# A change to a kernel

A Trainium2 kernel in raw Bass. Each change is traced through the code before it is run; then its result is given, and at the end why.

## The inputs

From the reference program:

~~~python
D_MODEL = 1024
BATCH = 1
SEQ = 512
DEPTH = 2
N_MIXERS = 2
N_REC_LAYERS = (DEPTH + 1) // 2
N_ATT_LAYERS = DEPTH // 2
EPS = 1e-6
D_RNN = D_MODEL
RG_BLOCKS = 4
RG_BW = D_RNN // RG_BLOCKS
CONV_W = 4
RG_C = 8.0
H_ATT = 16
D_QK = 64
D_V = 64
D_LAT = 128
H_IDX = 8
D_IDX = 64
TOPK_MAX = 256
Q_BLOCK = 128
ATT_SCALE = D_QK ** -0.5
IDX_W_SCALE = (H_IDX ** -0.5) * (D_IDX ** -0.5)
ATT_IN_SPLITS = [H_ATT * D_QK,
                 H_ATT * D_QK + D_LAT,
                 H_ATT * D_QK + D_LAT + H_IDX * D_IDX,
                 H_ATT * D_QK + D_LAT + H_IDX * D_IDX + D_IDX]
ATT_IN_DIM = ATT_IN_SPLITS[-1] + H_IDX
NUM_BUCKETS = 32
MAX_DISTANCE = 128
MAX_EXACT = NUM_BUCKETS // 2
D_FF = 4 * D_MODEL
DEPTH_2 = 1
GLA_HEADS = 4
GLA_KEY_DIM = D_MODEL // 2
GLA_VALUE_DIM = D_MODEL
GLA_HEAD_K = GLA_KEY_DIM // GLA_HEADS
GLA_HEAD_V = GLA_VALUE_DIM // GLA_HEADS
GATE_RANK = 16
GATE_NORMALIZER = 16.0
CHUNK = 64
POOL_GROUPS = 4
POOL_WIDTH = D_MODEL // 2
def setup_inputs(seed=0):
    out = dict(first_inputs(seed))
    for name, value in second_inputs(seed + 1).items():
        if name != "x":
            out[name + "_2"] = value
    return out
def setup_inputs(seed=0):
    import zlib
    import numpy as np
    out = dict(_drawn_inputs(seed))
    spreads = {}
    factors = {'rec_b_a': 8.0,
     'rec_b_x': 8.0,
     'att_kv_norm_g': 8.0,
     'rel_bias': 2.812,
     'b_decay_fwd_2': 4.916,
     'b_decay_bwd_2': 4.915,
     'gla_norm_2': 3.555,
     'pool_scale_2': 2.723,
     'norm_ffn_2': 2.672}
    for name, (base, spread) in spreads.items():
        noise = np.random.default_rng([zlib.crc32(name.encode()), seed]).standard_normal(out[name].shape)
        drawn = base * np.exp(spread * noise) if base else spread * noise
        out[name] = __import__('jax').numpy.asarray(drawn.astype(out[name].dtype))
    for name, factor in factors.items():
        out[name] = (out[name] * factor).astype(out[name].dtype)
    return out
~~~

## The kernel

This version passes the check below. Parts that the changes do not touch are left out, as marked.

~~~python
import concourse.bass as bass
from concourse import mybir
from contextlib import ExitStack
import numpy as np
F = mybir.dt.float32
R = mybir.dt.float32r
BF = mybir.dt.bfloat16
U32 = mybir.dt.uint32
ALU = mybir.AluOpType
ACT = mybir.ActivationFunctionType
KB = 1024
S = 512
# ... lines 13 to 16 left out
    def add(self, *labels):
        for label in labels:
            assert label not in self.slot, label
            self.slot[label] = len(self.slot)
# ... lines 21 to 23 left out
    def bank(self, label):
        return self.banks[self.place(label)[0]]
# ... lines 26 to 28 left out
    def full(self, label):
        b, k = self.place(label)
        return self.filled[b], k + 1
    def free(self, label):
        b, k = self.place(label)
        return self.emptied[b], k + 1
    def put(self, label):
        return self.filled[self.place(label)[0]], 1
    def take(self, label):
        return self.emptied[self.place(label)[0]], 1
class Steps:
    def __init__(self, sem):
        self.sem, self.n = sem, 0
    def inc(self):
        self.n += 1
        return self.sem, 1
    def now(self):
        return self.sem, self.n
# ... lines 47 to 57 left out
def program(nc, I, out, scratch):
    ctx = ExitStack()
    def sem(name):
        return ctx.enter_context(nc.semaphore(name))
# ... lines 62 to 73 left out
    X = at("X", o_x, [128, 8, S])
    Ahi = at("Ahi", o_ahi, [128, 8, S], R)
    Alo = at("Alo", o_alo, [128, 8, S], R)
    stage = [at("stage", o_stage + i * 8 * KB, [128, 8, 256]) for i in range(2)]
    whi = [at("whi", o_whi + i * 8 * KB, [128, 8, 256], R) for i in range(2)]
    wlo = [at("wlo", o_wlo + i * 8 * KB, [128, 8, 256], R) for i in range(2)]
# ... lines 80 to 90 left out
    def pool(name, kb, shape, dt=F):
        return at(name, o_pool + kb * KB, shape, dt)
    def f32(ap):
        return ap.bitcast(F)
    ident = const("ident", [128, 128])
    identb = const("identb", [128, 128], BF)
    ones = const("ones", [128, 128])
    onesc = const("onesc", [128, 1])
    epsc = const("epsc", [128, 1])
    cols = const("cols", [128, 153])
    maskf = const("maskf", [128, 128])
    maskb = const("maskb", [128, 128])
    half = const("half", [128, 16])
# ... lines 104 to 111 left out
    ring = Ring(banks[:6], [sem(f"s_full{i}") for i in range(6)], [sem(f"s_free{i}") for i in range(6)])
# ... lines 113 to 126 left out
    units, u_of, u_end, on_pool = [], {}, {}, set()
# ... lines 128 to 130 left out
        u_of[label] = len(units)
# ... lines 132 to 137 left out
    ain, wo = I["att_w_in"][0, :, :], I["att_w_o"][0, :, :]
# ... lines 139 to 166 left out
    for label, n0 in ((("Q", 0), Q0), (("K", 0), K0), (("V", 0), V0), (("V", 1), V0 + 256), (("Q", 1), Q0 + 256), (("R", 0), R0),
                      (("K", 1), K0 + 256), (("R", 1), R0 + 256), (("GA", 0), GA0), (("V", 2), V0 + 512), (("R", 2), R0 + 512),
                      (("GA", 1), GA0 + 256), (("V", 3), V0 + 768), (("R", 3), R0 + 768), (("GA", 2), GA0 + 512), (("GA", 3), GA0 + 768)):
# ... lines 170 to 175 left out
    for g in range(3):
        if g < 2:
            plan_ffn(g + 1)
# ... lines 179 to 185 stand in the diff
        loaded[u % 2] += 16 * len(pieces)
        t_load.append(loaded[u % 2])
# ... lines 188 to 198 left out
    def ring_mlp(l):
        blocks(("up", l, 0), 8, [("root", l)])
        for g in range(4):
# ... lines 202 to 208 stand in the diff
        ring.add(*[("ga", n, g, j) for g in range(2) for j in range(2)])
        u_end["ga", n // 2 * 2] = ("ga", n, 1, 1)
    blocks(("gate",), 8)
# ... lines 212 to 219 left out
    for m in range(8):
# ... lines 221 to 223 left out
        u_end["q", m // 2] = ("q", m)
# ... lines 225 to 237 stand in the diff
    ring_mlp(1)
# ... lines 239 to 286 left out
    blocks(("fd", 2), 6)
# ... lines 288 to 305 stand in the diff
    s_mix, s_yh, s_yl = sem("s_mix"), sem("s_yh"), sem("s_yl")
# ... lines 307 to 309 left out
    s_kkd, s_csq, s_c = (sem(n) for n in ("s_kkd", "s_csq", "s_c"))
# ... lines 311 to 317 stand in the diff
    s_std, s_var, s_x2, s_sz = sem("s_std"), sem("s_var"), sem("s_x2"), sem("s_sz")
# ... lines 319 to 323 left out
    s_ft, s_fgate, s_fu = sem("s_ft"), sem("s_fgate"), sem("s_fu")
# ... lines 325 to 331 stand in the diff
    XC = pool("XC", 0, [128, 8, S])
# ... lines 333 to 335 left out
    TR = pool("TR", 64, [128, 8, S])
    U = pool("U", 32, [128, 8, S])
    YSh, YSl = pool("YSh", 16, [128, 8, S], R), pool("YSl", 32, [128, 8, S], R)
    tmp = [pool("tmp", 80 + 2 * i, [128, S]) for i in range(6)]
# ... lines 340 to 353 left out
    pT = [pool("pT", 98 + 2 * i, [128, 4, 128]) for i in range(4)]
# ... lines 355 to 363 left out
    stat = pool("stat", 93.75, [128, 8, 4])
# ... lines 365 to 397 left out
    tiles = [(j, h) for j in range(4) for h in range(16)]
# ... lines 399 to 413 left out
    def scored(dot):
        j, h = dot
# ... lines 416 to 421 stand in the diff
        j = tiles[i][0]
        return (pt[i % 8] if j else pt0[i % 8])[:, 0:(j + 1) * 128]
    def x_there(k):
        return s_xin[k if k < 2 else k // 2 + 1], 16
    def whole(u):
        return max(k.stop for k, _, _ in units[u]), max(n.stop for _, n, _ in units[u])
    def sync_program(e):
# ... lines 429 to 449 left out
        load_x(4, 6, 2)
# ... lines 451 to 456 stand in the diff
        for j in range(4):
# ... lines 458 to 463 left out
    def gpsimd_program(e):
        def lo(u):
            s = u % 2
            nk, n = whole(u)
            e.wait_ge(s_hi, u + 1)
            e.tensor_tensor(lo_of(u)[:, 0:nk, 0:n], stage[s][:, 0:nk, 0:n], f32(hi_of(u)[:, 0:nk, 0:n]), ALU.subtract).then_inc(s_lo[s], 1)
        def square(fill, m, ready):
            n = SQ[fill] + m
            e.wait_ge(*ready)
            if m == 0:
                e.tensor_tensor(sqa[:, :], X[:, m, :], X[:, m, :], ALU.mult).then_inc(s_sq, 1)
            else:
                e.wait_ge(s_sq, n)
                e.tensor_tensor(sqt[:, :], X[:, m, :], X[:, m, :], ALU.mult).then_inc(s_pstep, 1)
                pstep[0] += 1
                e.wait_ge(s_pstep, pstep[0])
                e.tensor_tensor(sqa[:, :], sqa[:, :], sqt[:, :], ALU.add).then_inc(s_sq, 1)
# ... lines 481 to 483 left out
        e.memset(ones[:, :], 1.0).then_inc(s_const, 1)
        e.memset(onesc[:, :], 1.0).then_inc(s_const, 1)
        e.memset(epsc[:, :], 1e-6).then_inc(s_const, 1)
        e.wait_ge(s_const, CONST["ident0"])
        e.affine_select(out=ident[:, :], in_=ident[:, :], compare_op=ALU.not_equal, fill=1.0, base=0,
                        pattern=[[-1, 128]], channel_multiplier=1).then_inc(s_const, 1)
# ... lines 490 to 501 stand in the diff
            return e.affine_select(out=view, in_=view, compare_op=op, fill=0.0, base=first,
                                   pattern=[[step, view.shape[1]]], channel_multiplier=mult)
        e.wait_ge(s_const, CONST["maskf0"])
        keep(maskf[:, :], ALU.is_ge, -1, 1, 0).then_inc(s_const, 1)
        e.wait_ge(s_const, CONST["maskf1"])
        keep(maskf[:, 64:128], ALU.is_ge, 1, 0, -64).then_inc(s_const, 1)
# ... lines 508 to 576 left out
        lo(53)
# ... lines 578 to 583 stand in the diff
        e.wait_ge(s_osl, 8)
        for m in range(8):
            square("mlp1", m, ring.free(("wo", m)))
# ... lines 587 to 639 left out
    def tensor_program(e):
        def begin(label):
            sem_, n = ring.before(label)
            if n:
                e.wait_ge(sem_, n)
            return ring.bank(label)
        def take_unit(label):
            u = u_of[label]
            e.wait_ge(s_lo[u % 2], u // 2 + 1)
            return u
        def three(ps, hi, lo, rh, rl, first, last):
            e.matmul(ps, hi, rh, start=first, stop=False)
            e.matmul(ps, hi, rl, start=False, stop=False)
            return e.matmul(ps, lo, rh, start=False, stop=last)
        def product(label, s, c0_, hi, lo, nk=8, k0=0, ka=0, width=128, ready=None, n0=0):
            ps = begin(label)
            for k in range(nk):
                if ready is not None:
                    e.wait_ge(ready, n0 + ka + k + 1)
                i = three(ps[0:width, :], hi_of(s)[:, k0 + k, c0_:c0_ + width], lo_of(s)[:, k0 + k, c0_:c0_ + width],
                          hi[:, ka + k, :], lo[:, ka + k, :], k == 0, k == nk - 1)
            i.then_inc(*ring.put(label))
        def gemm(name, n, hi, lo, ready, n0, nk=8, hook=None, first=0):
            for m in range(first, first + n):
                if m % 2 == 0:
                    s = take_unit((*name, m // 2))
                product((*name, m), s, m % 2 * 128, hi, lo, nk=nk, ready=ready if m == first else None, n0=n0)
                if m == 1 and hook:
                    hook()
        def transposes(label, parts, ident_=ident):
# ... lines 670 to 673 left out
        def root(label, fill):
            ps = begin(label)
            e.wait_ge(s_sq, SQ[fill] + 8)
            e.matmul(ps[:, :], ones[:, :], sqa[:, :], start=True, stop=True).then_inc(*ring.put(label))
        e.wait_ge(s_const, CONST["ident"])
        def turn_identity(n):
# ... lines 680 to 685 stand in the diff
                e.wait_ge(s_lo_a, k // 2 + 1)
            else:
                take_unit(("xr", 0))
            e.wait_ge(s_alo, k + 1)
            for m in range(2):
                i = three(first[m][:, :], whi[0][:, k, m * 128:(m + 1) * 128], wlo[0][:, k, m * 128:(m + 1) * 128], Ahi[:, k, :], Alo[:, k, :], k == 0, k == 7)
                if k == 7:
# ... lines 693 to 701 stand in the diff
            for g in range(2):
                for j in range(2):
# ... lines 704 to 710 stand in the diff
                ps = ring.bank(("ro", m)) if half else begin(("ro", m))
                for k in range(4 * half, 4 * half + 4):
                    if m == 0:
                        e.wait_ge(s_yl, k + 1)
                    i = three(ps[:, :], hi_of(s)[:, k, m % 2 * 128:m % 2 * 128 + 128], lo_of(s)[:, k, m % 2 * 128:m % 2 * 128 + 128],
# ... lines 716 to 722 stand in the diff
                if g < 3:
                    gemm(("up", l, g + 1), 8, Ahi, Alo, None, 0)
                gemm(("dn", l, g), 8, Hhi[g % 2], Hlo[g % 2], s_hlo, 32 * l + 8 * g)
# ... lines 726 to 733 left out
        ps = begin("wit")
# ... lines 735 to 738 left out
        ps = begin("cn")
        e.wait_ge(s_csq, 1)
        e.matmul(ps[:, :], ones[:, :], cvar[:, :], start=True, stop=True).then_inc(*ring.put("cn"))
        def dots_of(group):
            for label in group:
                _, j, h = label
# ... lines 745 to 772 left out
        for c in range(8):
            ps = begin(("K", c))
            e.matmul(ps[:, :], ukT[:, c, :], cT[:, :], start=True, stop=True).then_inc(*ring.put(("K", c)))
        def values_of(j, i):
            ps = begin(("val", j, i))
            if j == 0 and i == 0:
# ... lines 779 to 790 stand in the diff
                if j == 0:
# ... lines 792 to 802 stand in the diff
            g, c = t // 4, t % 4
            if t % 4 == 0 and g >= 2:
                e.wait_ge(s_osl, g - 1)
# ... lines 806 to 809 left out
# ... lines 810 to 816 stand in the diff
            if m % 2 == 0 and half == 0:
                take_unit(("wo", m // 2))
            s = u_of["wo", m // 2]
            ps = ring.bank(("wo", m)) if half else begin(("wo", m))
            for k in range(4 * half, 4 * half + 4):
                i = three(ps[:, :], hi_of(s)[:, k, m % 2 * 128:m % 2 * 128 + 128], lo_of(s)[:, k, m % 2 * 128:m % 2 * 128 + 128],
# ... lines 823 to 847 stand in the diff
        gemm(("wo",), 4, OSh, OSl, None, 0, first=4)
        mlp(1)
        s = take_unit("lr")
# ... lines 851 to 853 left out
        ps = begin("ss")
        e.wait_ge(s_tsp, 14)
        e.matmul(ps[:, :], ones[:, :], sqa[:, :], start=True, stop=True).then_inc(*ring.put("ss"))
        ps = begin("ss2")
# ... lines 858 to 862 left out
        ps = begin("rt")
# ... lines 864 to 991 left out
        def last_product(m, half):
            label, s, cols = ("fd", 2, m), u_of["fd", 2, 3], slice(256 * half, 256 * half + 256)
# ... lines 994 to 1035 left out
        for j in (2, 3):
            turn_y(7, j).then_inc(*ring.put(("y", 1, j)))
    def scalar_program(e):
        st = Steps(s_act)
        def hi(u):
# ... lines 1041 to 1047 stand in the diff
            e.activation(Ahi[:, m, :], X[:, m, :], ACT.Identity, scale=gc).then_inc(s_ahi, 1)
        def std_of(label, n):
            e.wait_ge(*ring.full(label))
            e.activation(std[:, :], ring.bank(label)[:, :], ACT.Sqrt, bias=epsc[:, 0:1], scale=1.0 / n).then_inc(*ring.take(label))
# ... lines 1052 to 1070 left out
        first_weights(3, s_w[0], s_hi)
# ... lines 1072 to 1082 stand in the diff
        e.activation(spl[:, 16:24], c1("lam", 0, 8), ACT.Abs).then_inc(s_spl, 1)
        e.wait_ge(s_spl, 1)
# ... lines 1085 to 1110 stand in the diff
            e.wait_ge(*ring.free(("ga", c // 2, 0, c % 2)))
            if c > 1:
                e.wait_ge(s_w1, c - 1)
            e.activation(tmp[2 + c % 2][:, :], TR[:, c, :], ACT.Tanh, bias=spl[:, 8 + c:9 + c], scale=spl[:, 8 + c:9 + c]).then_inc(s_dec, 1)
            e.wait_ge(s_dec, 2 * c + 1)
            e.activation(TR[:, c, :], TR[:, c, :], ACT.Exp, bias=spl[:, c:c + 1], scale=spl[:, c:c + 1]).then_inc(s_dec, 1)
        def gelu(m):
            e.wait_ge(*ring.free(("gate", m)))
            e.activation(G[:, m, :], G[:, m, :], ACT.Gelu_apprx_tanh).then_inc(s_gelu, 1)
        def y_high(c):
# ... lines 1121 to 1137 stand in the diff
        gelu(0)
        gelu(1)
        gelu(2)
        hi(9)
        for step, c in ((y_high, 0), (gelu, 3), (y_high, 1), (gelu, 4), (y_high, 2)):
            step(c)
        hi(10)
# ... lines 1145 to 1154 stand in the diff
                if m == 4:
                    e.wait_ge(*ring.full(("ro", 5)))
# ... lines 1157 to 1193 left out
        def weighted(group):
            for label in group:
                _, j, h = label
# ... lines 1197 to 1231 left out
        def exponent(i):
            j, h = tiles[i]
            p = p_of(i)
            e.wait_ge(*ring.free(("s", i)))
            e.activation(p, p, ACT.Exp, bias=stat[:, i % 8, 0:1], scale=-1.0, accum_out=stat[:, i % 8, 1:2]).then_inc(s_exp, 1)
# ... lines 1237 to 1263 stand in the diff
            if what == "e":
                e.wait_ge(*ring.free(("wo", m)))
# ... lines 1266 to 1360 left out
        for h in range(4):
# ... lines 1362 to 1371 left out
                gate_tanh(h - 1)
# ... lines 1373 to 1387 stand in the diff
                copy_v(h + 1)
# ... lines 1389 to 1391 left out
        for what, m in product_order(8):
# ... lines 1393 to 1409 left out
        for what, m in product_order(4):
# ... lines 1411 to 1414 left out
        for what, m in product_order(8):
# ... lines 1416 to 1455 left out
        def scaled_y(n, m, half):
            cols = slice(256 * half, 256 * half + 256)
# ... lines 1458 to 1474 left out
    def vector_program(e):
        st = Steps(s_dve)
        def lo(u):
            if u in on_pool:
                return
            s = u % 2
            nk, n = whole(u)
            e.wait_ge(s_hi, u + 1)
            e.tensor_tensor(lo_of(u)[:, 0:nk, 0:n], stage[s][:, 0:nk, 0:n], f32(hi_of(u)[:, 0:nk, 0:n]), ALU.subtract).then_inc(s_lo[s], 1)
# ... lines 1484 to 1492 left out
        def root(label, fill):
            e.wait_ge(*ring.free(label))
            e.reciprocal(rstd[:, :], std[:, :]).then_inc(s_rstd, 1)
            e.wait_ge(s_rstd, RSTD[fill])
# ... lines 1497 to 1516 left out
        e.wait_ge(s_hi_b, 1)
# ... lines 1518 to 1528 stand in the diff
        def shifted(m):
# ... lines 1530 to 1533 left out
        for m in range(8):
# ... lines 1535 to 1550 left out
            e.wait_ge(*ring.free(("xr", m)))
            e.wait_ge(s_tap, m + 1)
            for k in range(1, 4):
                i = e.scalar_tensor_tensor(x, p[:, k:k + S], c1("convw", 8 * k + m), x, ALU.mult, ALU.add)
# ... lines 1555 to 1562 stand in the diff
            for c in blocks_:
                e.wait_ge(*ring.free(("ga", c // 2, 1, c % 2)))
                e.scalar_tensor_tensor(XC[:, c, :], tmp[c % 2][:, :], 1.0, XC[:, c, :], ALU.add, ALU.mult).then_inc(s_v, 1)
        def bound(*blocks_):
            for c in blocks_:
                e.wait_ge(s_dec, 2 * c + 2)
                e.tensor_tensor(tmp[4][:, :], TR[:, c, :], TR[:, c, :], ALU.mult).then_inc(s_a2, 1)
                e.wait_ge(s_a2, c + 1)
                e.scalar_tensor_tensor(U[:, c, :], tmp[4][:, :], 1.0, tmp[2 + c % 2][:, :], ALU.add, ALU.mult).then_inc(s_w1, 1)
                e.wait_ge(s_w1, c + 1)
# ... lines 1573 to 1584 left out
        def y_low(*blocks_):
            for c in blocks_:
                e.wait_ge(s_yh, c + 1)
                e.tensor_tensor(YSl[:, c, :], XC[:, c, :], f32(YSh[:, c, :]), ALU.subtract).then_inc(s_yl, 1)
# ... lines 1589 to 1607 stand in the diff
        mix(0)
# ... lines 1609 to 1629 left out
        lo(11)
# ... lines 1631 to 1641 stand in the diff
                e.wait_ge(*ring.free(("ro", m)))
                scaled_lo("mlp0", m, c1("mlp0", m))
# ... lines 1644 to 1702 left out
        def rounds():
            for j in (1, 2, 3):
# ... lines 1705 to 1707 left out
                for i in range(16):
# ... lines 1709 to 1714 stand in the diff
        search = rounds()
        for m in range(8):
            scale_out(QT[:, m, :], ("q", m))
# ... lines 1718 to 1724 stand in the diff
            nk = (j + 1) * 128
            p, s4, label = p_of(i), stat[:, i % 8, :], ("s", i)
# ... lines 1727 to 1733 left out
            e.tensor_tensor_reduce(out=p, in0=ring.bank(label)[:, 0:nk], in1=GB[:, h, 127 + 128 * j::-1], scale=-1.0, scalar=3.0e38,
                                   op0=ALU.add, op1=ALU.min, accum_out=s4[:, 0:1]).then_inc(*ring.take(label))
        def over_sum(i):
            e.wait_ge(s_exp, i + 1)
# ... lines 1738 to 1745 stand in the diff
            e.wait_ge(s_osh, g + 1)
            e.tensor_tensor(OSl[:, c0_:c0_ + 4, rows], banks[6 + g % 2][:, :].rearrange("p (c q) -> p c q", c=4), f32(OSh[:, c0_:c0_ + 4, rows]),
                            ALU.subtract).then_inc(s_osl, 1)
        def copy_values(j):
# ... lines 1750 to 1776 stand in the diff
                lo(u_of["wo", m] + 1)
            if what == "e":
                add_x(("wo", m), m)
                e.wait_ge(*ring.free(("wo", m)))
# ... lines 1781 to 1895 left out
        for h in range(4):
# ... lines 1897 to 1920 left out
# ... lines 1921 to 1929 stand in the diff
# ... lines 1930 to 1936 left out
        for what, m in product_order(8):
# ... lines 1938 to 1947 left out
        for what, m in product_order(4):
# ... lines 1949 to 1984 left out
        for what, m in product_order(4):
# ... lines 1986 to 1990 left out
        for what, m in product_order(8):
# ... lines 1992 to 2029 left out
        def last_x(n, m, half):
            cols = slice(256 * half, 256 * half + 256)
# ... lines 2032 to 2060 left out
_INS = ["rec_w_in", "rec_w_a", "rec_w_x", "rec_w_out", "att_w_in", "att_w_uk", "att_w_uv", "att_w_o", "rel_bias", "mlp_w_up", "mlp_w_down",
        "w_in_2", "w_decay_up_fwd_2", "w_decay_up_bwd_2", "w_branch_gla_2", "w_pool_group_2", "w_out_2", "w_ffn_in_2", "w_ffn_out_2"]
def tables():
# ... lines 2064 to 2067 left out
    onehot = (np.arange(32)[:, None] == bucket[None, :]).astype(np.float32)
# ... lines 2069 to 2074 left out
def kernel(**inputs):
# ... lines 2076 to 2080 left out
    arrays, args = {}, {}
# ... lines 2082 to 2088 stand in the diff
    out = nc.dram_tensor("out", (1, 512, 1024), _mybir.dt.float32, kind="ExternalOutput").ap()
# ... lines 2090 to 2093 left out
~~~

## The check

Each version is built for the chip and then run in the instruction-level simulator with its race detector on. The run must end, and the outputs must be finite and agree with the reference within bounds. A version can fail by a data race, a semaphore race, a deadlock, NaN or inf, wrong values, a read of memory that it has not written, or a refusal by the build. The simulator fills memory that was never written with NaN and refuses most reads of bytes that still belong to an earlier tile.

## Change 1, to the kernel above

~~~diff
--- before.py
+++ after.py
@@ -179,7 +179,7 @@
         panels(("fd", g), fout, 0, 1024, *FG[g])
     s_w = [sem("s_load0"), sem("s_load1")]
     s_load_a, s_load_b = [sem(f"s_load_a{i}") for i in range(3)], sem("s_load_b")
-    s_hi_a, s_lo_a, s_hi_b, s_lo_b = (sem(n) for n in ("s_hi_a", "s_lo_a", "s_hi_b", "s_lo_b"))
+    s_hi_a, s_lo_a, s_hi_b, s_lo_b, s_hi_c, s_lo_c = (sem(n) for n in ("s_hi_a", "s_lo_a", "s_hi_b", "s_lo_b", "s_hi_c", "s_lo_c"))
     s_hi, s_lo = sem("s_hi"), [sem("s_lo0"), sem("s_lo1")]
     loaded, t_load = [0, 0], []
     for u, pieces in enumerate(units):
@@ -202,7 +202,7 @@
             if g < 3:
                 blocks(("up", l, g + 1), 8)
             blocks(("dn", l, g), 8)
-    ring.add(("xr", 0), ("xr", 1), ("xr", 2), "root_x", *[("xr", m) for m in range(3, 8)])
+    ring.add(("xr", 0), ("xr", 1), ("xr", 2), ("xr", 3), "root_x", *[("xr", m) for m in range(4, 8)])
     for m in range(4):
         u_end["xr", m] = ("xr", 2 * m + 1)
     for n in range(4):
@@ -225,13 +225,16 @@
         if m == 3:
             ring.add(("uk", 0), ("uk", 1))
     ring.add(*[("K", c) for c in range(8)])
-    for t in range(34):
-        if t < 32:
-            ring.add(("s", 2 * t), ("s", 2 * t + 1))
+    for t in range(24):
+        ring.add(("s", 2 * t), ("s", 2 * t + 1))
         if t < 8:
             ring.add(("val", t // 2, t % 2))
         if t >= 2:
-            ring.add(("t", 2 * t - 4), *([("wo", 0)] if t == 33 else []), ("t", 2 * t - 3))
+            ring.add(("t", 2 * t - 4), ("t", 2 * t - 3))
+    for t in range(24, 32, 2):
+        ring.add(*[("s", 2 * t + x) for x in range(4)])
+        ring.add(*[("t", 2 * t - 4 + x) for x in range(4)])
+    ring.add(("t", 60), ("t", 61), ("t", 62), ("wo", 0), ("t", 63))
     ring.add(*[("wo", m) for m in range(1, 8)])
     for m in range(4):
         u_end["wo", m] = ("wo", 2 * m + 1)
@@ -288,18 +291,18 @@
     ring.add(*[("y", 0, j) for j in range(4)], ("fd", 2, 6), ("fd", 2, 7), *[("y", 1, j) for j in range(4)])
     u_end["fd", 2, 3] = ("fd", 2, 7)
     ends = [u_end[label] for label, u in sorted(u_of.items(), key=lambda x: x[1])]
-    s_cols, s_xin, s_x4 = sem("s_cols"), [sem(f"s_xin{b}") for b in range(5)], sem("s_x4")
+    s_cols, s_xin, s_xtok = sem("s_cols"), [sem(f"s_xin{b}") for b in range(5)], [sem(f"s_xtok{b}") for b in range(4)]
     s_const = sem("s_const")
     CONST = {name: i + 1 for i, name in enumerate(["ident0", "identb0", "ones", "onesc", "eps", "ident", "identb",
                                                    "maskf0", "maskb0", "maskf1", "masks", "maskb1", "maskb2"])}
     s_ahi, s_alo = sem("s_ahi"), sem("s_alo")
-    FILL = {"rec": 0, "mlp0": 8, "att": 16, "mlp1": 24, "gla": 32, "ffn": 40}
+    FILL = {"mlp0": 8, "att": 16, "mlp1": 24, "gla": 32, "ffn": 40}
     s_sq = sem("s_sq")
-    SQ = {"rec": 0, "mlp0": 8, "att": 16, "mlp1": 24, "ffn": 32, "out": 40}
+    SQ = {"mlp0": 0, "att": 8, "mlp1": 16, "ffn": 24, "out": 32}
     s_rstd = sem("s_rstd")
-    RSTD = {"rec": 1, "mlp0": 2, "att": 3, "mlp1": 4, "gla": 5, "ffn": 6}
+    RSTD = {"mlp0": 1, "att": 2, "mlp1": 3, "gla": 4, "ffn": 5}
     s_dve, s_act = sem("s_dve_steps"), sem("s_act_steps")
-    s_vec = sem("s_vec")
+    s_ssq, s_ssd, s_diag, s_vec = sem("s_ssq"), sem("s_ssd"), sem("s_diag"), sem("s_vec")
     s_xc, s_xch, s_xcl, s_spl, s_spl2 = sem("s_xc"), sem("s_xch"), sem("s_xcl"), sem("s_spl"), sem("s_spl2")
     s_v, s_dec, s_a2, s_w1, s_r, s_ux, s_scan = (sem(n) for n in ("s_v", "s_dec", "s_a2", "s_w1", "s_r", "s_ux", "s_scan"))
     s_gelu, s_tap = sem("s_gelu"), sem("s_tap")
@@ -311,7 +314,7 @@
     s_pen, s_found = [sem(f"s_pen{j}") for j in range(4)], sem("s_found")
     s_sco = [sem(f"s_sco{j}") for j in range(4)]
     s_rel, s_relp, s_relw = sem("s_rel"), sem("s_relp"), sem("s_relw")
-    s_exp, s_rec, s_p, s_pv = (sem(n) for n in ("s_exp", "s_rec", "s_p", "s_pv"))
+    s_exp, s_rec, s_p, s_pd, s_pv = (sem(n) for n in ("s_exp", "s_rec", "s_p", "s_pd", "s_pv"))
     s_osh, s_osl = sem("s_osh"), sem("s_osl")
     s_tsa, s_tsp = sem("s_tsa"), sem("s_tsp")
     s_wd, s_wp, s_ic, s_cm = sem("s_wd"), sem("s_wp"), sem("s_ic"), sem("s_cm")
@@ -325,7 +328,11 @@
     s_y, s_rtok, s_yt, s_fh, s_xh = sem("s_y"), sem("s_rtok"), sem("s_yt"), sem("s_fh"), sem("s_xh")
     s_sqh, s_rts, s_last = sem("s_sqh"), sem("s_rts"), sem("s_last")
     s_out = [sem(f"s_out{j}") for j in range(4)]
-    x4 = pool("x4", 48, [128, 4, S])
+    xtok = pool("xtok", 0, [128, 4, 1024])
+    xsq = pool("xsq", 16, [128, 1024])
+    diag = pool("diag", 20, [128, 4, 128])
+    ssq = pool("ssq", 22, [128, 8])
+    xsd = pool("xsd", 24, [128, 1024])
     NT = 94
     sqt, sqa, std, rstd = (pool(n, NT + 2 * i, [128, S]) for i, n in enumerate(("sqt", "sqa", "std", "rstd")))
     gt = [pool("gt", 102 + 2 * i, [128, S]) for i in range(2)]
@@ -416,6 +423,15 @@
         if h == 0:
             return s_relw, {1: 1, 2: 2, 3: 3, 0: 11}[j]
         return (s_rel, 7 * (j - 1) + h) if j in (1, 2) else (s_relp, 7 * (3 - j) // 3 + h)
+    def pT_of(i):
+        j, b = tiles[i][0], i % 8
+        return pT[b // 2][:, 2 * (b % 2):2 * (b % 2) + j + 1, :] if j < 2 else pT[i % 4][:, 0:j + 1, :]
+    def pT_read(i):
+        return i - 7 if i < 32 else 2 * i - 38 if i < 36 else i - 3
+    def gathers(t):
+        return [t - 4] if t < 19 else [15, 16] if t == 19 else [t - 3]
+    def scaled_by_dve(i):
+        return tiles[i][0] == 3 and i % 4 == 3
     def by_dve(i):
         return tiles[i][0] == 3 and i % 2 == 1
     def p_of(i):
@@ -451,6 +467,9 @@
         load_first(3, s_w[0])
         e.dma_start(stage[1][:, :, 0:128], units[1][0][2][:, :, 0:128]).then_inc(s_load_b, 16)
         e.dma_start(stage[1][:, :, 128:256], units[1][0][2][:, :, 128:256]).then_inc(s_w[1], 16)
+        xtin = I["x"].rearrange("o (b p) n -> p (o b) n", p=128)
+        for b in range(4):
+            e.dma_start(xtok[:, b, :], xtin[:, b, :]).then_inc(s_xtok[b], 16)
         for u in range(2, len(units)):
             load(u)
         oview = out.rearrange("o (b p) n -> p (o b) n", p=128)
@@ -490,12 +509,6 @@
         e.wait_ge(s_const, CONST["identb0"])
         e.affine_select(out=identb[:, :], in_=identb[:, :], compare_op=ALU.not_equal, fill=1.0, base=0,
                         pattern=[[-1, 128]], channel_multiplier=1).then_inc(s_const, 1)
-        for m in range(4):
-            square("rec", m, x_there(m))
-        for m in range(4, 8):
-            e.wait_ge(s_x4, m - 3)
-            e.wait_ge(s_sq, SQ["rec"] + m)
-            e.tensor_tensor(sqa[:, :], sqa[:, :], x4[:, m - 4, :], ALU.add).then_inc(s_sq, 1)
         e.memset(maskf[:, :], 1.0).then_inc(s_const, 1)
         e.memset(maskb[:, :], 1.0).then_inc(s_const, 1)
         def keep(view, op, mult, step, first):
@@ -578,6 +591,8 @@
         lo(54)
         penalty(2)
         for i, (j, h) in enumerate(tiles):
+            if scaled_by_dve(i):
+                continue
             e.wait_ge(s_rec, i + 1)
             p = p_of(i)
             e.tensor_scalar(p, p, stat[:, i % 8, 2:3], None, ALU.mult).then_inc(s_p, 1)
@@ -680,6 +695,12 @@
             for i in range(n):
                 e.transpose(banks[7][:, i % 4 * 128:(i % 4 + 1) * 128], ident[:, :], ident[:, :])
         turn_identity(24)
+        def first_root():
+            ps = begin("root_x")
+            e.wait_ge(s_diag, 4)
+            for j in range(4):
+                t = e.matmul(ps[:, j * 128:(j + 1) * 128], ones[:, :], diag[:, j, :], start=True, stop=True)
+            t.then_inc(*ring.put("root_x"))
         first = [begin(("xr", m)) for m in range(2)]
         for k in range(8):
             if k < 6:
@@ -693,9 +714,16 @@
                     i.then_inc(*ring.put(("xr", m)))
         e.wait_ge(s_lo_b, 1)
         product(("xr", 2), u_of["xr", 1], 0, Ahi, Alo)
-        root("root_x", "rec")
-        product(("xr", 3), take_unit(("xr", 1)), 128, Ahi, Alo)
-        gemm(("xr",), 4, Ahi, Alo, None, 0, first=4)
+        s, ps = take_unit(("xr", 1)), begin(("xr", 3))
+        for k in range(8):
+            if k == 4:
+                first_root()
+            i = three(ps[:, :], whi[1][:, k, 128:256], wlo[1][:, k, 128:256], Ahi[:, k, :], Alo[:, k, :], k == 0, k == 7)
+        i.then_inc(*ring.put(("xr", 3)))
+        e.wait_ge(s_lo_c, 1)
+        product(("xr", 4), u_of["xr", 2], 0, Ahi, Alo)
+        product(("xr", 5), take_unit(("xr", 2)), 128, Ahi, Alo)
+        gemm(("xr",), 2, Ahi, Alo, None, 0, first=6)
         for n in range(4):
             if n % 2 == 0:
                 s = take_unit(("ga", n))
@@ -704,7 +732,7 @@
                     product(("ga", n, g, j), s, j * 128, XCh, XCl, nk=2, k0=(n % 2) * 4 + g * 2, ka=2 * n, ready=s_xcl if g == 0 and j == 0 else None)
         gemm(("gate",), 8, Ahi, Alo, None, 0)
         for half in range(2):
-            for m in range(4):
+            for m in range(6):
                 if half == 0 and m % 2 == 0:
                     s = take_unit(("ro", m // 2))
                 s = u_of["ro", m // 2]
@@ -716,7 +744,7 @@
                               YSh[:, k, :], YSl[:, k, :], k == 0, k == 7)
                 if half:
                     i.then_inc(*ring.put(("ro", m)))
-        gemm(("ro",), 4, YSh, YSl, None, 0, first=4)
+        gemm(("ro",), 2, YSh, YSl, None, 0, first=6)
         def mlp(l):
             gemm(("up", l, 0), 8, Ahi, Alo, s_alo, FILL[f"mlp{l}"], hook=lambda: root(("root", l), f"mlp{l}"))
             for g in range(4):
@@ -779,12 +807,12 @@
                 e.wait_ge(s_uv, 16)
             e.matmul(ps[:, :], cT[:, j * 128:(j + 1) * 128], w_uv[:, 8 * i:8 * i + 8, :].rearrange("p h v -> p (h v)"),
                      start=True, stop=True).then_inc(*ring.put(("val", j, i)))
-        def logits(t):
+        def logits(t, n=2):
             j = tiles[2 * t][0]
             nk = (j + 1) * 128
             if t % 8 == 0:
                 e.wait_ge(s_pen[j], 1)
-            for i in (2 * t, 2 * t + 1):
+            for i in range(2 * t, 2 * t + n):
                 h = tiles[i][1]
                 p0 = (h % 2) * 64
                 ps = begin(("s", i))
@@ -792,11 +820,14 @@
                     e.wait_ge(*ring.free(("K", h // 2)))
                     e.wait_ge(*ring.free(("q", h // 2)))
                 e.matmul(ps[:, 0:nk], QT[p0:p0 + 64, h // 2, j * 128:(j + 1) * 128], KT[p0:p0 + 64, h // 2, 0:nk], start=True, stop=False)
-            for i in (2 * t, 2 * t + 1):
+            for i in range(2 * t, 2 * t + n):
                 e.matmul(ring.bank(("s", i))[:, 0:nk], identb[:, :], pen[:, wk_off[j]:wk_off[j] + nk], start=False, stop=True).then_inc(*ring.put(("s", i)))
         def turn_p(i):
             j, h = tiles[i]
-            e.wait_ge(s_p, i + 1)
+            if scaled_by_dve(i):
+                e.wait_ge(s_pd, (i - 48) // 4 + 1)
+            else:
+                e.wait_ge(s_p, i + 1 - max(i - 47, 0) // 4)
             transposes(("t", i), [p_of(i)[:, k * 128:(k + 1) * 128] for k in range(j + 1)])
         def gather(t):
             j, h = tiles[2 * t]
@@ -810,7 +841,7 @@
             for k in range(j + 1):
                 for x in range(2):
                     i = e.matmul(banks[6 + g % 2][64 * x:64 * x + 64, c * 128:(c + 1) * 128], VT[:, k, (h + x) * 64:(h + x + 1) * 64],
-                                 pT[(2 * t + x) % 4][:, k, :], start=(k == 0), stop=(k == j))
+                                 pT_of(2 * t + x)[:, k, :], start=(k == 0), stop=(k == j))
                     if k == j:
                         i.then_inc(s_pv, 1)
         def out_half(m, half):
@@ -823,25 +854,34 @@
                           OSh[:, k, :], OSl[:, k, :], k == 0, k == 7)
             if half:
                 i.then_inc(*ring.put(("wo", m)))
-        for t in range(32 + 3):
-            if t < 32:
-                logits(t)
+        for t in range(24):
+            logits(t)
             if t < 8:
                 values_of(t // 2, t % 2)
-            if 2 <= t < 34:
+            if t >= 2:
                 turn_p(2 * t - 4)
-                if t == 33:
-                    gather(30)
-                    e.wait_ge(s_osl, 7)
-                    out_half(0, 0)
                 turn_p(2 * t - 3)
-            if t == 34:
-                out_half(1, 0)
-                gather(31)
-                out_half(2, 0)
-                out_half(3, 0)
-            elif 3 <= t < 33:
-                gather(t - 3)
+            if t >= 4:
+                for pair_ in gathers(t):
+                    gather(pair_)
+        for t in range(24, 32, 2):
+            logits(t, 4)
+            for i in range(2 * t - 4, 2 * t):
+                turn_p(i)
+            gather(t - 3)
+            gather(t - 2)
+        turn_p(60)
+        turn_p(61)
+        gather(29)
+        turn_p(62)
+        gather(30)
+        e.wait_ge(s_osl, 7)
+        out_half(0, 0)
+        turn_p(63)
+        out_half(1, 0)
+        gather(31)
+        out_half(2, 0)
+        out_half(3, 0)
         e.wait_ge(s_osl, 8)
         for m in range(4):
             out_half(m, 1)
@@ -1041,7 +1081,9 @@
             s = u % 2
             nk, n = whole(u)
             e.wait_ge(s_w[s], t_load[u])
-            if u >= 2:
+            if u == u_of["ro", 2]:
+                e.wait_ge(*ring.full(("gate", 7)))
+            elif u >= 2:
                 e.wait_ge(*ring.full(ends[u - 2]))
             e.activation(hi_of(u)[:, 0:nk, 0:n], stage[s][:, 0:nk, 0:n], ACT.Copy).then_inc(s_hi, 1)
         def scaled_hi(m, gc):
@@ -1072,11 +1114,20 @@
         first_hi(7)
         e.wait_ge(s_load_b, 16)
         e.activation(whi[1][:, :, 0:128], stage[1][:, :, 0:128], ACT.Copy).then_inc(s_hi_b, 1)
-        for m in range(4, 8):
-            e.activation(x4[:, m - 4, :], X[:, m, :], ACT.Square).then_inc(s_x4, 1)
         e.wait_ge(s_w[1], 16)
         e.activation(whi[1][:, :, 128:256], stage[1][:, :, 128:256], ACT.Copy).then_inc(s_hi, 1)
-        hi(2)
+        for j in (2, 3):
+            if j == 3:
+                e.wait_ge(s_ssq, 1)
+            e.wait_ge(s_xtok[j], 16)
+            e.activation(xsq[:, :], xtok[:, j, :], ACT.Square, accum_out=ssq[:, j:j + 1]).then_inc(s_ssq, 1)
+        e.wait_ge(s_ssq, 2)
+        e.wait_ge(s_ssd, 2)
+        e.activation(ssq[:, 4:8], ssq[:, 0:4], ACT.Sqrt, bias=epsc[:, 0:1], scale=1.0 / 1024).then_inc(s_ssq, 1)
+        e.wait_ge(s_w[0], t_load[2])
+        e.wait_ge(*ring.full(ends[0]))
+        e.activation(whi[0][:, :, 0:128], stage[0][:, :, 0:128], ACT.Copy).then_inc(s_hi_c, 1)
+        e.activation(whi[0][:, :, 128:256], stage[0][:, :, 128:256], ACT.Copy).then_inc(s_hi, 1)
         def first_tap(m):
             e.wait_ge(*ring.free(("xr", m)))
             e.activation(XC[:, m, :], pads[m % 3][:, 0:S], ACT.Identity, scale=c1("convw", m), bias=c1("convb", m)).then_inc(s_tap, 1)
@@ -1085,26 +1136,27 @@
         e.activation(spl[:, 16:24], spl[:, 16:24], ACT.Exp, scale=-1.0).then_inc(s_spl, 1)
         e.wait_ge(s_spl, 2)
         e.activation(spl[:, 16:24], spl[:, 16:24], ACT.Ln, bias=onesc[:, 0:1]).then_inc(s_spl, 1)
+        def gate_half(n, g):
+            for j in range(2):
+                c, label = 2 * n + j, ("ga", n, g, j)
+                e.wait_ge(*ring.full(label))
+                if g == 0:
+                    e.activation(TR[:, c, :], ring.bank(label)[:, :], ACT.Tanh, bias=half[:, c:c + 1], scale=0.5).then_inc(*ring.take(label))
+                else:
+                    if c > 1:
+                        e.wait_ge(s_v, c - 1)
+                    e.activation(tmp[c % 2][:, :], ring.bank(label)[:, :], ACT.Tanh, bias=half[:, 8 + c:9 + c], scale=0.5).then_inc(*ring.take(label))
         def gates(n):
-            for g in range(2):
-                for j in range(2):
-                    c, label = 2 * n + j, ("ga", n, g, j)
-                    e.wait_ge(*ring.full(label))
-                    if g == 0:
-                        e.activation(TR[:, c, :], ring.bank(label)[:, :], ACT.Tanh, bias=half[:, c:c + 1], scale=0.5).then_inc(*ring.take(label))
-                    else:
-                        if c > 1:
-                            e.wait_ge(s_v, c - 1)
-                        e.activation(tmp[c % 2][:, :], ring.bank(label)[:, :], ACT.Tanh, bias=half[:, 8 + c:9 + c], scale=0.5).then_inc(*ring.take(label))
-        std_of("root_x", 1024)
+            gate_half(n, 0)
+            gate_half(n, 1)
         first_tap(0)
         for m in range(8):
             if m < 7:
                 first_tap(m + 1)
-            if m in (2, 4, 6):
-                hi(m // 2 + 2)
-            if m == 7:
-                gates(0)
+            if m % 2 == 1:
+                hi(m // 2 + 3)
+            if m in (5, 6):
+                gate_half(0, m - 5)
             e.wait_ge(s_xc, m + 1)
             e.activation(XCh[:, m, :], XC[:, m, :], ACT.Copy).then_inc(s_xch, 1)
         def decay(c):
@@ -1121,17 +1173,18 @@
             e.wait_ge(s_mix, c + 1)
             e.activation(YSh[:, c, :], XC[:, c, :], ACT.Copy).then_inc(s_yh, 1)
         gates(1)
-        hi(6)
         e.wait_ge(s_spl2, 2)
         decay(0)
+        hi(7)
         decay(1)
         gates(2)
         decay(2)
         gates(3)
-        hi(7)
-        for c in range(3, 8):
+        for c in range(3, 6):
             decay(c)
         hi(8)
+        decay(6)
+        decay(7)
         for c in range(8):
             e.wait_ge(s_w1, c + 1)
             e.activation(U[:, c, :], U[:, c, :], ACT.Sqrt, scale=0.25).then_inc(s_r, 1)
@@ -1145,10 +1198,12 @@
         for step, c in ((y_high, 3), (gelu, 5), (y_high, 4), (gelu, 6), (y_high, 5)):
             step(c)
         hi(11)
-        for step, c in ((gelu, 7), (y_high, 6), (y_high, 7)):
-            step(c)
+        gelu(7)
+        hi(12)
+        y_high(6)
+        y_high(7)
         for what, m in product_order(8):
-            if what == "w" and m:
+            if what == "w" and m > 1:
                 hi(u_of["ro", m] + 1)
             if what == "e":
                 e.wait_ge(*ring.free(("ro", m)))
@@ -1237,27 +1292,37 @@
         def copy_pT(i):
             j, h = tiles[i]
             e.wait_ge(*ring.full(("t", i)))
-            if i > 3:
-                e.wait_ge(s_pv, i - 3)
-            e.activation(pT[i % 4][:, 0:j + 1, :].rearrange("p a c -> p (a c)"), ring.bank(("t", i))[:, 0:(j + 1) * 128], ACT.Copy).then_inc(*ring.take(("t", i)))
+            if i > 7:
+                e.wait_ge(s_pv, pT_read(i))
+            e.activation(pT_of(i).rearrange("p a c -> p (a c)"), ring.bank(("t", i))[:, 0:(j + 1) * 128], ACT.Copy).then_inc(*ring.take(("t", i)))
         def copy_out_hi(g):
             j, c0_ = g // 2, g % 2 * 4
             e.wait_ge(s_pv, 8 * g + 8)
             e.activation(OSh[:, c0_:c0_ + 4, j * 128:(j + 1) * 128], banks[6 + g % 2][:, :].rearrange("p (c q) -> p c q", c=4), ACT.Copy).then_inc(s_osh, 1)
-        for t in range(32 + 3):
+        for t in range(24):
             if t == 0:
                 copy_values(0)
-            if t < 32:
-                exponent(2 * t)
-                exponent(2 * t + 1)
+            exponent(2 * t)
+            exponent(2 * t + 1)
             if t < 8 and t % 2 == 0 and t:
                 copy_values(t // 2)
-            if 2 <= t < 34:
+            if t >= 2:
                 copy_pT(2 * t - 4)
-                if not by_dve(2 * t - 3):
-                    copy_pT(2 * t - 3)
-            if t >= 3 and (t - 3) % 4 == 3:
+                copy_pT(2 * t - 3)
+            if t in (7, 11, 15, 19, 22):
+                copy_out_hi(t // 4 - 1)
+        for t in range(24, 32, 2):
+            for x in (0, 1):
+                exponent(2 * t + 2 * x)
+                exponent(2 * t + 2 * x + 1)
+                for i in (2 * t - 4 + 2 * x, 2 * t - 3 + 2 * x):
+                    if not by_dve(i):
+                        copy_pT(i)
+            if t in (26, 30):
                 copy_out_hi((t - 3) // 4)
+        for t in (32, 33):
+            copy_pT(2 * t - 4)
+        copy_out_hi(7)
         for what, m in product_order(8):
             if what == "w" and m:
                 hi(u_of["wo", m] + 1)
@@ -1373,15 +1438,15 @@
             if h < 3:
                 decays(h + 1)
                 decay_factors(h + 1)
+            if h == 0:
+                hi(u_of["K", 1] + 1)
             out_squares(h)
             if h < 3:
                 remaining(h + 1)
             out_root(h)
-            if h == 0:
-                hi(u_of["K", 1] + 1)
-            elif h < 3:
+            if 0 < h < 3:
                 hi(u_of["V", h + 1] + 1)
-            else:
+            elif h == 3:
                 hi(u_of["GA", 3] + 1)
             out_scaled(h)
             if 0 < h < 3:
@@ -1518,11 +1583,28 @@
         e.tensor_tensor(wlo[1][:, :, 0:128], stage[1][:, :, 0:128], f32(whi[1][:, :, 0:128]), ALU.subtract).then_inc(s_lo_b, 1)
         e.wait_ge(s_hi, 2)
         e.tensor_tensor(wlo[1][:, :, 128:256], stage[1][:, :, 128:256], f32(whi[1][:, :, 128:256]), ALU.subtract).then_inc(s_lo[1], 1)
+        for j in (0, 1):
+            if j == 1:
+                e.wait_ge(s_ssd, 1)
+            e.wait_ge(s_xtok[j], 16)
+            e.tensor_tensor_reduce(out=xsd[:, :], in0=xtok[:, j, :], in1=xtok[:, j, :], scale=1.0, scalar=0.0, op0=ALU.mult, op1=ALU.add,
+                                   accum_out=ssq[:, j:j + 1]).then_inc(s_ssd, 1)
         for i in range(3):
             e.memset(pads[i][:, 0:3], 0.0).then_inc(*st.inc())
         e.tensor_scalar(half[:, 0:16], c1("b_a", 0, 16), 0.5, None, ALU.mult).then_inc(s_vec, 1)
-        lo(2)
-        root("root_x", "rec")
+        e.wait_ge(s_ssq, 3)
+        e.reciprocal(ssq[:, 0:4], ssq[:, 4:8]).then_inc(*st.inc())
+        e.wait_ge(*st.now())
+        e.wait_ge(s_const, CONST["ident"])
+        for j in range(4):
+            e.tensor_scalar(diag[:, j, :], ident[:, :], ssq[:, j:j + 1], None, ALU.mult).then_inc(s_diag, 1)
+        e.wait_ge(s_hi_c, 1)
+        e.tensor_tensor(wlo[0][:, :, 0:128], stage[0][:, :, 0:128], f32(whi[0][:, :, 0:128]), ALU.subtract).then_inc(s_lo_c, 1)
+        e.wait_ge(*ring.full("root_x"))
+        e.tensor_copy(rstd[:, :], ring.bank("root_x")[:, :]).then_inc(*ring.take("root_x"))
+        e.wait_ge(s_hi, 3)
+        e.tensor_tensor(wlo[0][:, :, 128:256], stage[0][:, :, 128:256], f32(whi[0][:, :, 128:256]), ALU.subtract).then_inc(s_lo[0], 1)
+        e.wait_ge(*ring.free("root_x"))
         def xc_low(m):
             e.wait_ge(s_xch, m + 1)
             e.tensor_tensor(XCl[:, m, :], XC[:, m, :], f32(XCh[:, m, :]), ALU.subtract).then_inc(s_xcl, 1)
@@ -1555,8 +1637,8 @@
                 i.then_inc(*(st.inc() if k < 3 else (s_xc, 1)))
                 if k < 3:
                     e.wait_ge(*st.now())
-            if m in (2, 4, 6):
-                lo(m // 2 + 2)
+            if m % 2 == 1:
+                lo(m // 2 + 3)
         e.wait_ge(s_xc, 8)
         xc_low(7)
         def driven(*blocks_):
@@ -1589,19 +1671,20 @@
         def gate_out(m):
             scale_out(G[:, m, :], ("gate", m))
         driven(0, 1, 2, 3)
-        lo(6)
-        bound(0, 1)
+        bound(0)
+        lo(7)
+        bound(1)
         driven(4, 5)
         bound(2)
         driven(6, 7)
-        lo(7)
         e.wait_ge(*ring.full(("ga", 3, 1, 1)))
         bound(3)
         gate_out(0)
-        bound(4, 5, 6)
+        bound(4)
+        lo(8)
+        bound(5, 6)
         gate_out(1)
         bound(7)
-        lo(8)
         scan(0, 1)
         gate_out(2)
         scan(2)
@@ -1631,11 +1714,12 @@
         mix(6)
         y_low(5)
         gate_out(7)
+        lo(12)
         mix(7)
         y_low(6)
         y_low(7)
         for what, m in product_order(8):
-            if what == "w" and m:
+            if what == "w" and m > 1:
                 lo(u_of["ro", m] + 1)
             if what == "e":
                 add_x(("ro", m), m)
@@ -1709,6 +1793,7 @@
                     if i or j > 1:
                         e.wait_ge(s_found, 16 * (j - 1) + i)
                     e.max(t8[:, 0, :], wsl).then_inc(*st.inc())
+                    yield
                     e.wait_ge(*st.now())
                     e.match_replace(wsl, t8[:, 0, :], wsl, -3.4e38).then_inc(s_found, 1)
                     yield
@@ -1718,7 +1803,7 @@
             for h in range(4):
                 if m < 2 and (m or h):
                     score(2, 4 * m + h)
-            for _ in range((4, 4, 7, 8, 4, 4, 4, 3)[m]):
+            for _ in range(2 * (4, 4, 7, 8, 4, 4, 4, 3)[m]):
                 next(search)
         def soften(i):
             j, h = tiles[i]
@@ -1738,8 +1823,8 @@
             e.reciprocal(stat[:, i % 8, 2:3], stat[:, i % 8, 1:2]).then_inc(s_rec, 1)
         def copy_pT(i):
             e.wait_ge(*ring.full(("t", i)))
-            e.wait_ge(s_pv, i - 3)
-            e.tensor_copy(pT[i % 4][:, :, :].rearrange("p a c -> p (a c)"), ring.bank(("t", i))[:, :]).then_inc(*ring.take(("t", i)))
+            e.wait_ge(s_pv, pT_read(i))
+            e.tensor_copy(pT_of(i).rearrange("p a c -> p (a c)"), ring.bank(("t", i))[:, :]).then_inc(*ring.take(("t", i)))
         def out_lo(g):
             j, c0_ = g // 2, g % 2 * 4
             rows = slice(j * 128, (j + 1) * 128)
@@ -1750,27 +1835,38 @@
             label = ("val", j, 1)
             e.wait_ge(*ring.full(label))
             e.tensor_copy(VT[:, j, 512:1024], ring.bank(label)[:, :]).then_inc(*ring.take(label))
-        for t in range(32 + 3):
-            if t < 32:
-                soften(2 * t)
-                if t:
-                    over_sum(2 * t - 1)
-                soften(2 * t + 1)
-                over_sum(2 * t)
-            if t == 32:
-                over_sum(63)
-            if 2 <= t < 34 and by_dve(2 * t - 3):
-                copy_pT(2 * t - 3)
+        def scale_p(i):
+            e.wait_ge(s_rec, i + 1)
+            e.tensor_scalar(p_of(i), p_of(i), stat[:, i % 8, 2:3], None, ALU.mult).then_inc(s_pd, 1)
+        for t in range(24):
+            soften(2 * t)
+            if t:
+                over_sum(2 * t - 1)
+            if 2 <= t <= 21:
+                next(search)
+            soften(2 * t + 1)
+            over_sum(2 * t)
             if t < 8 and t % 2 == 1:
                 copy_values(t // 2)
-            if t in (2, 5, 8, 10, 12, 14, 16, 17, 18, 19):
-                next(search)
-            if t == 20:
+            if t in (8, 12, 16, 20, 23):
+                out_lo((t + 1) // 4 - 2)
+            if t == 22:
                 wsl = work[:, wk_off[3]:wk_off[3] + S]
                 e.wait_ge(s_found, 48)
                 e.tensor_scalar(pen[:, wk_off[3]:wk_off[3] + S], wsl, -3.2e38, -1e30, ALU.is_gt, ALU.mult).then_inc(s_pen[3], 1)
-            if t >= 7 and (t - 7) % 4 == 0:
-                out_lo((t - 7) // 4)
+        for t in range(24, 32, 2):
+            for x in range(4):
+                soften(2 * t + x)
+                if x or t == 24:
+                    over_sum(2 * t + x - 1)
+                if by_dve(2 * t - 4 + x):
+                    copy_pT(2 * t - 4 + x)
+            over_sum(2 * t + 3)
+            scale_p(2 * t + 3)
+            if t in (26, 30):
+                out_lo((t - 6) // 4)
+        copy_pT(61)
+        copy_pT(63)
         out_lo(7)
         for what, m in product_order(8):
             if what == "w":
@@ -1921,9 +2017,10 @@
             if h < 3:
                 decays(h + 1)
                 queries(h + 1)
+            if h == 0:
+                lo(u_of["K", 1] + 1)
             out_over_root(h)
             if h == 0:
-                lo(u_of["K", 1] + 1)
                 scale_out(QK[:, 5, :], ("qk", 5))
                 scale_out(QK[:, 7, :], ("qk", 7))
             elif h < 3:
@@ -2082,7 +2179,7 @@
     onehot, inv = tables()
     laid = {"onehot": onehot, "invcount": inv, "xT": _np.ascontiguousarray(inputs["x"][0].T),
             "cols": _np.ascontiguousarray(_np.concatenate([_np.asarray(inputs[name]).reshape(-1, 128) for name in _COLS]).T)}
-    for name in _INS + ["xT", "cols", "onehot", "invcount"]:
+    for name in _INS + ["x", "xT", "cols", "onehot", "invcount"]:
         a = laid[name] if name in laid else _np.ascontiguousarray(inputs[name])
         arrays[f"in_{name}"] = a
         args[name] = nc.dram_tensor(f"in_{name}", a.shape, _mybir.dt.from_np(a.dtype), kind="ExternalInput").ap()
~~~

### Trace

1. The hunks, in order.
- Semaphores `s_hi_c`, `s_lo_c`, `s_xtok`, `s_ssq`, `s_ssd`, `s_diag` and `s_pd` are added. `FILL`, `SQ` and `RSTD` are renumbered.
- Ring order: `xr 3` precedes `root_x`; attention tiles 48 to 63 go in fours.
- Buffers `xtok` (16 KB at 0), `xsq`, `diag`, `ssq` and `xsd` replace `x4`. `pT_of`, `pT_read` and `gathers` give eight half-size slots for j < 2.
- DMA loads token-major x, and gpsimd drops the "rec" squares.
- PE: `first_root`, the split of unit 2, `ro` halves over six blocks, a new attention schedule.
- Scalar: the `ro 2` wait, squares of `xtok`, split gates, and `hi(6)`, `hi(7)`, `hi(8)`, `hi(12)` moved.
- Vector: the first root, moved `lo` calls, a finer search, `scale_p`.
- In the last mixer, unit `K 1`+1 is converted earlier. The host passes `x`.

2. First root. Scalar squares blocks 2 and 3 and waits `s_ssq` 1 between them, because both write `xsq`. Vector does blocks 0 and 1, with `s_ssd` 1 between. The Sqrt waits `s_ssq` 2 and `s_ssd` 2, and the reciprocal waits `s_ssq` 3. Each `diag[:, j]` is the identity times one reciprocal per token; `ones.T @ diag` gives that token's value on every partition, in columns j*128 onward. Four `start=True` matmuls share a bank on disjoint columns. The Trainium skill's PSUM page says such a start clears bits and not data, so all four survive. `first_tap` writes XC over `xtok` only after the Sqrt's waits. Values and order hold.

3. Unit 2. Scalar makes `s_hi_c` 1, then the third `s_hi`. Vector waits both and increments `s_lo_c` and `s_lo[0]` to 2. `take_unit(("xr", 2))` asks 2//2+1 = 2. This agrees.

4. Does `ro 2` overwrite weights of `ro 0` in use? `hi_of` is left out. The old line `if m == 4: e.wait_ge(*ring.full(("ro", 5)))` guards writes to `Ahi[:, 4]`, which suggests that unit's home is there. The new wait on `gate 7` full would suit that home. The printed lines show no fault here.

5. Unit numbers, needed for the moved `hi` calls. There are four `xr` units, two `ga` units (`take_unit(("ga", n))` for even n), then four `gate` units: `ro 0` is 10. The check is the old code, which called `hi(11)` and then, at m = 1, `hi(u_of["ro", 1] + 1)` = `hi(12)`. So `ga 0` is 4, `ga 2` is 5, `gate` is 6 to 9. `u_end["ga", n // 2 * 2] = ("ga", n, 1, 1)` gives `ends[4]` = (ga,1,1,1) and `ends[5]` = (ga,3,1,1).

6. Moved `hi(3)` to `hi(6)`. `hi(5)` at m = 5 waits `xr 7` full. Its slot is 8, whose bank was slot 2 (`xr 2`), already released for `first_tap(2)`. `hi(6)` at m = 7 waits (ga,1,1,1). Count ga positions as 4n+2g+j: this is 7, and it reuses the bank of 1, (ga,0,0,1). `gate_half(0, 0)` at m = 5 released it, and `gate_half(0, 1)` ran at m = 6. The inputs are XC blocks 2 and 3 only. This passes.

7. Now `hi(7)`. Scalar's order is `gates(1)`, the wait on `s_spl2`, `decay(0)`, `hi(7)`, `decay(1)`, `gates(2)`. In `hi(7)`, 7 is not `u_of["ro", 2]`, so `e.wait_ge(*ring.full(ends[5]))` asks that (ga,3,1,1) be full. Its position is 15. With six ring banks its bank is that of position 9, (ga,2,0,1). Position 14 likewise reuses position 8, (ga,2,0,0).

8. Who releases positions 8 and 9? Only `ring.take(label)` on the Tanh in `gate_half(2, 0)`, on Scalar, inside `gates(2)`. That stands after `hi(7)` in the same program. After `gates(1)` positions 0 to 7 are released, so PE can fill positions up to 13 and stops in `begin` of position 14, (ga,3,1,0). Position 15 is never started.

9. Can another engine break it? Vector's `lo(7)` waits `s_hi` 8, which is `hi(7)`'s own increment. Vector takes no ga bank. PE issues its program in order and does not skip the wait. In the old order `hi(7)` came after `gates(3)`, when all ga banks were released. The wait therefore closes a cycle: Scalar waits for PE's position 15, PE for Scalar's release of position 8.

10. Remaining places, briefly. Search: 96 yields, taken as 2*38 = 76 plus 20 for t = 2 to 21. `s_p` for tile 62 asks 63-3 = 60, and three tiles were skipped: right. `s_pd` for tile 63 asks 4, and 51, 55, 59, 63 give four. `pT_read(32)` = 26 covers tiles 24 and 25 in the shared slot; `pT_read(35)` = 32 covers 30 and 31.

11. Gathers: t = 18 does 14, t = 19 does 15 and 16, t = 23 does 20, t = 24 does 21 and 22. `gather(24)` asks `s_osl` 5, given by `out_lo(4)` at Vector t = 23. At t = 24, transposes 46 and 47 reuse the banks of logits 48 and 49, released by `soften`. Transpose 63 reuses the bank of transpose 58. No second cycle shows.

12. Weighing. The cycle in steps 7 to 9 rests on printed waits, a six-bank ring and program order, and it does not depend on timing. It stands in the first mixer, before attention, and no earlier race was found. The `hi_of` placement is unseen but would not remove the wait. The forecast is a deadlock at Scalar's `hi(7)` with PE held at (ga,3,1,0).

Verdict before the run: it deadlocks (chance of passing: 5 in 100).

### Result

The version deadlocked.

~~~text
DeadlockException: Deadlock detected!
simulate(): machine quiescent with 38 timeline(s) still parked — deadlock:
  core 0 I-11107: parked on SemWait { wait: SyncWait { sync_type: semaphore, id: 100, ant_name: Some("s_full0"), wait_mode: sem_ge_imm, wait_value: Some(5), wait_reg: None }, receive_overhead_ns: 8 }
  core 0 I-13018: parked on SemWait { wait: SyncWait { sync_type: semaphore, id: 124, ant_name: Some("s_hi"), wait_mode: sem_ge_imm, wait_value: Some(8), wait_reg: None }, receive_overhead_ns: 7 }
  core 0 I-1715: parked on SemWait { wait: SyncWait { sync_type: semaphore, id: 111, ant_name: Some("s_free5"), wait_mode: sem_ge_imm, wait_value: Some(3), wait_reg: None }, receive_overhead_ns: 29 }
[cut]
~~~

## Trying a fix

Steps 7 to 9 found this fault. `s_full0` at 5 is (ga,3,1,1), ring slot 24, awaited by `hi(7)`; `s_free5` at 3 is PE before (ga,3,1,0), slot 23; `s_hi` at 8 is Vector's `lo(7)`. The repair must put `hi(7)` behind `gates(2)`.

~~~diff
--- before.py
+++ after.py
@@ -1176,7 +1176,7 @@
         e.wait_ge(s_spl2, 2)
         decay(0)
-        hi(7)
         decay(1)
         gates(2)
+        hi(7)
         decay(2)
         gates(3)
~~~

`gates(2)` releases slots 17 to 20, so PE can fill slots 23 and 24 before `hi(7)` waits. `gates(2)` needs only `s_v` 4, from `driven(0, 1, 2, 3)`, which precedes Vector's `lo(7)`; `gates(3)` still follows `hi(7)`. No count or space changes. What remains is a later fault hidden by this one: the moved `K 1`+1 conversion, whose surroundings are left out, and the unseen home of `ro 2`. Chance of passing: 82 in 100.

The patched version passed the check.

The run confirms that `hi(7)` behind `gates(2)` ends the deadlock and that no further fault stops the check; the patched version was not run on a chip. The patch cures the fault. The forecast's "needs only `s_v` 4" is too narrow: `gate_half` also waits `ring.full(label)`. It gives up the conversion ahead of `gates(2)`, but keeps it ahead of `gates(3)`. The try's "must put `hi(7)` behind `gates(2)`" is too strict: a split after `gate_half(2, 0)` would also free both banks, though no run tested that.

## Why change 1 failed

The rule comes from the code: an engine must not wait in program order for a ring fill that needs its own later release. Before the change `hi(7)` stood after `gates(3)`, so every release that the fill needed came earlier in Scalar's program.

A chip would hang too, since these are real semaphore waits; the Trainium skill's page on hangs names an unsatisfiable set of waits as a cause. Not run on a chip.

The trace in hindsight. Steps 7 to 9 decided it, and step 5 gave the unit numbers they need. One detail of step 1 is false: `FILL` is not renumbered. It only loses its "rec" entry and keeps its other values, while `SQ` and `RSTD` are renumbered. The verdict does not rest on it. The trace counted ga positions from zero; nine labels stand before them in the ring, so its 14 and 15 are the try's slots 23 and 24. Recounted and in agreement: 96 search yields as 76 plus 20, `s_p` 60, `s_pd` 4, `pT_read` 26 and 32, `s_osl` 5. Step 4 rested on a guess about `hi_of`, which is left out, and the failure did not depend on it. The patched version keeps the new `ro 2` wait, the first root, the attention schedule and the moved `K 1`+1 conversion, so their open doubts close for the checker only.

To carry over. When a step that waits for a ring product is moved earlier on an engine that also empties the ring, count back by the number of banks from that product, and from each product before it. Check that every release needed from that engine stands before the wait in its own program, and that no release needed from another engine depends on a later step of this one.
